# A change to a kernel

A Trainium2 kernel in raw Bass. Each change is traced through the code before it is run; then its result is given, and at the end why.

## The inputs

From the reference program:

~~~python
D_MODEL = 1024
BATCH = 1
SEQ = 1024
DEPTH = 1
N_MLA_HEADS = 4
MLA_NOPE_DIM = 64
MLA_ROPE_DIM = 32
MLA_QK_DIM = MLA_NOPE_DIM + MLA_ROPE_DIM
MLA_V_DIM = 64
MLA_Q_RANK = 384
MLA_KV_RANK = 256
MLA_WIDTH = N_MLA_HEADS * MLA_V_DIM
N_FOX_HEADS = 4
FOX_HEAD_DIM = 64
FOX_WIDTH = N_FOX_HEADS * FOX_HEAD_DIM
FOX_FORGET_BIAS_INIT = 3.0
S5_GROUPS = 16
S5_GROUP_CH = 16
S5_STATE = 64
S5_WIDTH = S5_GROUPS * S5_GROUP_CH
N_BRANCHES = 3
BRANCH_WIDTH = 256
D_FF = 2816
CONV_WIDTH = 3
Q_BLOCK = 128
ROPE_THETA = 10000.0
NORM_EPS = 1e-6
NEG_INF = -1e30
IN_WIDTHS = (MLA_Q_RANK, MLA_KV_RANK, MLA_ROPE_DIM,
             FOX_WIDTH, FOX_WIDTH, FOX_WIDTH, N_FOX_HEADS,
             S5_WIDTH, N_BRANCHES * D_MODEL)
D_IN = sum(IN_WIDTHS)
kernel_name = "hybrid_mla_fox_s5_gated_trunk"
~~~

The reference program's inputs, by name, type and shape:

~~~text
x: float32 [1, 1024, 1024]
positions: int32 [1, 1024]
attn_norm_g: float32 [1, 1024]
w_in: float32 [1, 1024, 4772]
q_lat_norm_g: float32 [1, 384]
w_uq: float32 [1, 384, 4, 96]
kv_lat_norm_g: float32 [1, 256]
w_ukv: float32 [1, 256, 4, 128]
mla_q_norm_g: float32 [1, 96]
mla_k_norm_g: float32 [1, 96]
fox_q_norm_g: float32 [1, 64]
fox_k_norm_g: float32 [1, 64]
fox_f_bias: float32 [1, 4]
s5_lambda_re: float32 [1, 16, 64]
s5_lambda_im: float32 [1, 16, 64]
s5_b_re: float32 [1, 16, 64, 16]
s5_b_im: float32 [1, 16, 64, 16]
s5_c_re: float32 [1, 16, 16, 64]
s5_c_im: float32 [1, 16, 16, 64]
s5_d: float32 [1, 16, 16]
s5_log_step: float32 [1, 16]
s5_w_glu: float32 [1, 256, 256]
s5_b_glu: float32 [1, 256]
w_branch: float32 [1, 3, 256, 1024]
w_out: float32 [1, 1024, 1024]
ffn_norm_g: float32 [1, 1024]
w_up: float32 [1, 1024, 5632]
ffn_conv_w: float32 [1, 3, 5632]
w_down: float32 [1, 2816, 1024]
~~~

## The kernel

This version passes the check below. Parts that the changes do not touch are left out, as marked.

~~~python
from contextlib import ExitStack
import math
import numpy as np
import concourse.bass as bass
from concourse import mybir
F32 = mybir.dt.float32
F32R = mybir.dt.float32r
BF16 = mybir.dt.bfloat16
I32 = mybir.dt.int32
ALU = mybir.AluOpType
ACT = mybir.ActivationFunctionType
AX = mybir.AxisListType
P = 128
T, D, KD = 1024, 1024, 8
TT = T // P
BANK = 512
# ... lines 17 to 20 left out
FH, FD = 4, 64
GR, GC, ST = 16, 16, 64
# ... lines 23 to 27 left out
KR = FD + 2 * FH + 2
# ... lines 29 to 61 left out
def setup(nc, ctx, ins):
# ... lines 63 to 76 left out
    m.R = m.sb("split_arena", [P, RW], F32R)
# ... lines 78 to 82 left out
    def split_in_f(name, off, n):
        return nc.alloc_sbuf_tensor_at(name, [P, n], F32R, offset=f_at + 4 * off)[:]
    m.plain_in_r, m.split_in_f = plain_in_r, split_in_f
    m.bf16_in_r = lambda name, off, n: nc.alloc_sbuf_tensor_at(name, [P, n], BF16, offset=r_at + 4 * off)[:]
    m.ident = m.sb("ident", [P, P])
# ... lines 88 to 98 left out
    m.ps = ctx.enter_context(nc.psum_tensor("ps", [P, 8, BANK], F32))
# ... lines 100 to 105 left out
    m.scr_act = nc.dram_tensor("scr_act", (FF // P, P, T), F32, kind="Internal").ap()
    m.scr_lat = nc.dram_tensor("scr_lat", (P, TT * 672), F32, kind="Internal").ap()
    return m
def f32(ap):
    return ap.bitcast(F32)
class NormAndTurn:
    def __init__(self, m, tag, gain, squares_to, scaled_to):
        self.m, self.gain, self.squares_to, self.scaled_to = m, gain, squares_to, scaled_to
        self.rows = cols(m.F, 0, TT, D)
# ... lines 115 to 146 left out
    def turn(self, pe, fills):
        for n in fills:
            half, k = divmod(n, KD)
            if k == 0:
                pe.wait_ge(self.scaled, 4 * half + 4)
            if n >= 4:
                pe.wait_ge(self.done, n - 3)
            for j in range(4):
                t = self.m.nc.tensor.transpose(self.m.ps[:, n % 4, j * P:(j + 1) * P],
                                               self.scaled_to[:, 4 * half + j, k * P:(k + 1) * P], self.m.ident[:])
            t.then_inc(self.turned, 1)
# ... lines 158 to 170 left out
def stage_load_norm_project(m):
# ... lines 172 to 272 left out
        at = 0
# ... lines 274 to 302 left out
        at = slice(t * ndim, (t + 1) * ndim)
# ... lines 304 to 356 left out
        for half in range(2):
# ... lines 358 to 408 left out
    def scalar(act):
# ... lines 410 to 412 left out
        at = 44
# ... lines 414 to 417 left out
        def split(c, half):
            if c == 0:
                act.wait_ge(raw_in[1], 16)
                src = raw[1]
            else:
                act.wait_ge(raw_in[half], (32, 80)[half])
                act.wait_ge(pair_mm, mm_of(5))
                src = quarter[half]
# ... lines 426 to 485 left out
        def pair():
# ... lines 487 to 531 left out
    def vector(dve):
        step = m.dve_step.on(dve)
        V = nc.vector
# ... lines 535 to 576 left out
        def split(c, half):
            dve.wait_ge(w_hi_done, FIRST_SPLITS if c == 0 else b_split(6) + 1 + half)
            src = raw[1] if c == 0 else quarter[half]
# ... lines 580 to 589 left out
        def first_sum():
            dve.wait_ge(nrm.done, 2 * KD)
            for cut, to in ((slice(0, 2), spare), (slice(2, 4), s_sum[1][:, 2:4])):
                step(V.tensor_tensor(to, a11[0][:, cut], a21[0][:, cut], ALU.subtract))
                step(V.tensor_tensor(to, to, a11[1][:, cut], ALU.add))
                ins = V.tensor_tensor(to, to, a21[1][:, cut], ALU.subtract)
# ... lines 596 to 636 left out
        def pair():
            low, high, whole = slice(0, 2), slice(2, 4), slice(0, 4)
# ... lines 639 to 750 left out
class GateFill:
# ... lines 752 to 756 left out
        at = 2 * KD * T
# ... lines 758 to 761 left out
        self.w_in, self.hi, self.lo, self.half_mm, self.out, self.stored = (
            m.lasting_sem(f"gate_{n}") for n in ("w_in", "hi", "lo", "mm", "out", "stored"))
        self.at = {"pe": 0, "act": 0}
# ... lines 765 to 785 left out
    def tensor(self, pe, n):
        m, nc = self.m, self.m.nc
        for i in range(self.at["pe"], self.at["pe"] + n):
# ... lines 789 to 797 left out
            src = (m.h_hi, m.h_lo, m.h_hi)[which]
# ... lines 799 to 857 left out
    hi = slice(VD * (h % 2), VD * (h % 2) + VD)
    lo = slice(VD - VD * (h % 2), 2 * VD - VD * (h % 2))
    return vv[h][:, :, hi], vv[h][:, :, lo]
class Attention:
# ... lines 862 to 880 left out
        self.at = {f: n for n, f in enumerate(fills)}
# ... lines 882 to 904 left out
    def turn(self, pe, f):
        nc, m, x = self.m.nc, self.m, self.fills[f]
        if f >= 2:
            pe.wait_ge(self.lo, f - 1)
        bank = m.ps[:, 4 + f % 2, :]
        if x[0] == "p":
            _, s, a, n = x
            for j in range(n):
                tr = nc.tensor.transpose(bank[:, j * P:(j + 1) * P], self.p_buf[s % 2][:, (a + j) * P:(a + j + 1) * P], m.ident[:])
        else:
            what, h, half = x
            if h == 0:
                self.ready(pe, what, half)
            elif self.rows_ready:
                self.rows_ready(pe, what, h)
            src = self.q_of if what == "q" else self.k_of
            for j in range(4):
                tr = nc.tensor.transpose(bank[0:self.kd, j * P:(j + 1) * P], src(h, 4 * half + j), m.ident[:])
        tr.then_inc(self.turned, 1)
# ... lines 924 to 948 left out
        first, second = self.kept_at(2 * p), self.kept_at(2 * p + 1)
# ... lines 950 to 998 left out
        what, h, half = x
        to = self.q_t if what == "q" else self.k_t
# ... lines 1001 to 1011 left out
        (hi, _), src = self.place(f)
        gain = self.gain["qk".index(x[0])] if self.gain and x[0] in "qk" else 1.0
        self.m.nc.scalar.activation(hi, src, ACT.Copy, scale=gain).then_inc(self.hi, 1)
# ... lines 1015 to 1025 left out
        h, half = divmod(g, 2)
# ... lines 1027 to 1030 left out
        h, half, main, other = self.out_rows(g)
# ... lines 1032 to 1036 left out
        h, half, _, _ = self.out_rows(g)
# ... lines 1038 to 1087 left out
        V = self.m.nc.vector
# ... lines 1089 to 1093 left out
        (hi, lo), src = self.place(f)
# ... lines 1095 to 1102 left out
        h, half, main, _ = self.out_rows(g)
# ... lines 1104 to 1107 left out
        h, half, _, _ = self.out_rows(g)
# ... lines 1109 to 1147 left out
class PairedScores(Attention):
# ... lines 1149 to 1154 left out
    def turn(self, pe, f):
        nc, m, x = self.m.nc, self.m, self.fills[f]
        if f >= 2:
            pe.wait_ge(self.lo, f - 1)
        bank = m.ps[:, 4 + f % 2, :]
        if x[0] == "p":
            _, s, a, n = x
            for j in range(n):
                tr = nc.tensor.transpose(bank[:, j * P:(j + 1) * P], self.p_buf[s % 2][:, (a + j) * P:(a + j + 1) * P], m.ident[:])
        else:
            what, h, half = x
            if h == 0:
                self.ready(pe, what, half)
            rows, first = (KR, 0) if what == "q" else (FD, FH)
            for j in range(4):
                tr = nc.tensor.transpose(bank[0:rows, j * P:(j + 1) * P], m.aug[:, 4 * half + j, first + h, 0:rows], m.ident[:])
        tr.then_inc(self.turned, 1)
# ... lines 1172 to 1181 left out
        keys, at = (i + 1) * P, slice(i * P, (i + 1) * P)
# ... lines 1183 to 1191 left out
    def place(self, f):
# ... lines 1193 to 1195 left out
        cut, bank = slice(x[2] * BANK, (x[2] + 1) * BANK), self.m.ps[:, 4 + f % 2, :]
# ... lines 1197 to 1209 left out
        (hi, _), src = self.place(f)
        gain = self.gain_of(f, KR if x[0] == "q" else FD)
        self.m.nc.scalar.activation(hi, src, ACT.Copy, scale=gain).then_inc(self.hi, 1)
# ... lines 1213 to 1222 left out
        (hi, lo), src = self.place(f)
# ... lines 1224 to 1230 left out
def stage_fox(m):
# ... lines 1232 to 1296 left out
    def tensor(pe):
        pe.wait_ge(m.fox_bias, 2)
        pe.wait_ge(m.fox_aug_ready, 1)
        for t in range(TT):
            tr = nc.tensor.transpose(m.ps[0:KR - FD, 1 + t // 4, t % 4 * P:(t % 4 + 1) * P], aug[:, t, FH, FD:KR], m.ident[:])
        tr.then_inc(bias_turned, 1)
# ... lines 1303 to 1314 left out
    V = nc.vector
# ... lines 1316 to 1318 left out
        step(V.scalar_tensor_tensor(out=ang, in0=turns, scalar=-part, in1=ang, op0=ALU.mult, op1=ALU.add))
    step(V.tensor_scalar(ang, ang, PI32, -PI32, ALU.min, ALU.max))
    step(V.scalar_tensor_tensor(out=absang, in0=ang, scalar=-1.0, in1=ang, op0=ALU.mult, op1=ALU.min))
    return V.tensor_scalar(absang, absang, math.pi / 2, None, ALU.add)
def stage_mla(m, proj, fox, fox_att):
# ... lines 1324 to 1336 left out
    kept = m.plain_in_r("mla_rope", W0 + 6 * T, 512)
# ... lines 1338 to 1358 left out
    pos_t_done, q_sq, k_sq, sq_read, rows, late_rows, tables_moved = (m.sem(f"mla_{n}") for n in (
# ... lines 1360 to 1367 left out
    def rows_ready(pe, what, h):
        if h == 1:
            pe.wait_ge(rows, 1 + "qk".index(what))
        else:
            pe.wait_ge(late_rows, 2 * (h - 2) + 1 + "qk".index(what))
    def scale(which, h, half, V=nc.vector, step=m.dve_step):
# ... lines 1374 to 1383 left out
    def rope(which, h, tiles, sn, cs, tmp, V=nc.vector, step=m.dve_step):
# ... lines 1385 to 1396 left out
    def later_head(pool, h):
        pool.wait_ge(tables_moved, 2)
        for which in (1, 0):
            scale(which, h, None, nc.gpsimd, m.pool_step)
            rope(which, h, slice(0, TT), *moved[0:2], moved[2:4], nc.gpsimd, m.pool_step).then_inc(late_rows, 1)
            pool.wait_ge(late_rows, 2 * (h - 2) + 2 - which)
    def later(dve, s, first):
# ... lines 1404 to 1408 left out
        for h, which, turned in LATER[s]:
            if turned:
                rope(which, h, slice(0, TT), kept_rope[:, 0], kept_rope[:, 1], [kept_tmp[:, i] for i in range(2)]).then_inc(rows, 1)
# ... lines 1412 to 1418 left out
    J = GR // 2
# ... lines 1420 to 1423 left out
    m.s5_rows_in, m.s5_c_in, m.s5_b_in = (m.lasting_sem(f"s5_{n}_in") for n in ("rows", "c", "b"))
# ... lines 1425 to 1545 left out
    def tensor(pe):
# ... lines 1547 to 1550 left out
        nc.tensor.transpose(m.ps[:, 5, 0:TT], pos8[0:TT, :], m.ident[0:TT, 0:TT]).then_inc(pos_t_done, 1)
        pe.wait_ge(fill.out, 2 * FOX_UNITS + 1)
        pe.wait_ge(fox_att.o_sum, 2 * FH)
        for f in range(10):
# ... lines 1555 to 1560 left out
            for j in range(4):
                tr = nc.tensor.transpose(m.ps[:, f % 4, j * P:(j + 1) * P], lat[:, 4 * half + j, r * P:(r + 1) * P], m.ident[:])
            tr.then_inc(filled, 1)
# ... lines 1564 to 1593 left out
        V = nc.vector
# ... lines 1595 to 1668 left out
def s5(m, past, mla_att):
    nc = m.nc
    J = GR // 2
# ... lines 1672 to 1692 left out
    at = [16640]
# ... lines 1694 to 1702 left out
    rows = m.s5_rows + [cols(m.F, 14848, P)[0:J]]
# ... lines 1704 to 1712 left out
    ps = m.ps
# ... lines 1714 to 1718 left out
        first = 8 * (bank % 2) + bank // 2
# ... lines 1720 to 1770 left out
    def scalar(act):
        A = nc.scalar.activation
# ... lines 1773 to 1775 left out
        A(stp, stp, ACT.Exp).then_inc(s["exp1"], 1)
# ... lines 1777 to 1780 left out
        A(e9, a9, ACT.Exp).then_inc(s["sc9"], 1)
        A(l_im, p9, ACT.Sin).then_inc(s["sc9"], 1)
        A(l_re, t9, ACT.Sin).then_inc(s["sc9"], 1)
        for n in range(4):
            f, e = divmod(n, 2)
            act.wait_ge(s["u_ps"], 2 * f + 2)
            A(u_t[:, 8 * f:8 * f + 8, HALF_ROWS[e]], ps[:, 2 + 2 * e + f, :].rearrange("p (g c) -> p g c", c=ST), ACT.Copy).then_inc(s["u_cp"], 1)
        fill.scalar(act, S5_FIRST_HALVES * HALF_UNIT - UNIT // 2 - HALF_UNIT)
        fill.copy_made(act)
        for n in range(4):
            i, e = divmod(n, 2)
            act.wait_ge(s["w_ps"], 2 * i + 2)
            A(w_t[i][:, :, HALF_ROWS[e]], ps[:, 4 + i + 2 * e, :].rearrange("p (j c) -> p j c", c=ST), ACT.Copy).then_inc(s["w_cp"], 1)
        act.wait_ge(s["tab_a"], 1)
        A(tab[1], tab[1], ACT.Sin).then_inc(s["tab_s"], 1)
        A(tab[0], tab[0], ACT.Sin).then_inc(s["tab_s"], 1)
        fill.scalar(act, S5_SECOND - S5_LAST)
        fill.copy_made(act)
        for n, f in enumerate(BANK_ORDER):
            act.wait_ge(s["y_ps"], 2 * (n // 2 + 1))
            dst = y[:, :, groups_of(f), :].rearrange("p s g h -> p g s h")
            A(dst, ps[:, 4 + f, :].rearrange("p (g s h) -> p g s h", g=4, s=CH), ACT.Gelu_apprx_tanh).then_inc(s["y_cp"], 1)
        fill.scalar(act, S5_LAST)
        fill.copy_made(act)
    def glu_scalar(act):
        A = nc.scalar.activation
        for f in range(5):
            if f < 4:
# ... lines 1809 to 1811 left out
                A(sg[f % 2], ps[:, 4 + f, :], ACT.Sigmoid, bias=m.b_glu[:, f // 2:f // 2 + 1]).then_inc(s["g_sg"], 1)
            if f:
                mt, half = divmod(f - 1, 2)
                act.wait_ge(s["g_y"], f)
                A(m.br_hi[:, 4 + mt, half * BANK:(half + 1) * BANK], y_out(f - 1), ACT.Copy).then_inc(s["g_hi"], 1)
    def tensor(pe, between):
        I = m.ident
# ... lines 1819 to 1822 left out
        for i in range(3):
            tr = nc.tensor.transpose(ps[:, 7, i * J:(i + 1) * J], rows[i], I[0:J, 0:J])
        tr.then_inc(s["row_t"], 1)
# ... lines 1826 to 1830 left out
        for g in range(GR):
            for e, r in enumerate(HALF_ROWS):
                tr = nc.tensor.transpose(ps[:, 2 + 2 * e + g // 8, g % 8 * ST:(g % 8 + 1) * ST], u[r, g].rearrange("p s h -> p (s h)"), I[r, r])
                if g % 8 == 7:
                    tr.then_inc(s["u_ps"], 1)
# ... lines 1836 to 1838 left out
        for n in range(2 * J):
            i, j = divmod(n, J)
            for e, r in enumerate(HALF_ROWS):
                tr = nc.tensor.transpose(ps[:, 4 + i + 2 * e, j * ST:(j + 1) * ST], w[i][r, j].rearrange("p s h -> p (s h)"), I[r, r])
                if j == J - 1:
                    tr.then_inc(s["w_ps"], 1)
# ... lines 1845 to 1847 left out
        for j in range(J):
            for i, mat in enumerate((m_re, m_im)):
                for g2, r in enumerate(HALF_ROWS):
                    bank, cut = bank_of(2 * j + g2)
# ... lines 1852 to 1866 left out
        for g in range(GR):
            bank, cut = bank_of(g)
            nc.tensor.matmul(ps[:, 4 + bank, cut], u_t[:, g, :], toep[:, g, :], start=(cut.start == 0), stop=False, skip_group_check=True)
        pe.wait_ge(s["s_rdy"], 1)
        for j in range(J):
            for i, mat in enumerate((m_re, m_im)):
                for g2, r in enumerate(HALF_ROWS):
                    bank, cut = bank_of(2 * j + g2)
# ... lines 1875 to 1880 left out
        for mt in range(2):
            for st in range(CH):
                for e, r in enumerate(HALF_ROWS):
                    tr = nc.tensor.transpose(ps[:, 4 + 2 * mt + e, st * ST:(st + 1) * ST], y[r, st, 8 * mt:8 * mt + 8, :].rearrange("p g h -> p (g h)"), I[r, r])
                    if st == CH - 1:
                        tr.then_inc(s["yt_ps"], 1)
# ... lines 1887 to 1896 left out
    def vector(dve):
        step = m.dve_step.on(dve)
        V = nc.vector
        TTo, TS, STT = V.tensor_tensor, V.tensor_scalar, V.scalar_tensor_tensor
        dve.wait_ge(m.s5_rows_in, 48)
        V.tensor_copy(rows[2].rearrange("j (g p) -> j g p", g=2),
# ... lines 1903 to 1968 left out
        step(V.tensor_reduce(mask16, m.ident[:].rearrange("p (a h) -> p h a", h=GC), AX.X, ALU.add))
# ... lines 1970 to 1975 left out
        for n, f in enumerate(BANK_ORDER):
            dve.wait_ge(s["k_ps"], 2 * (n // 2 + 1))
            o = kk[:, groups_of(f), :]
            src = ps[:, f, :].rearrange("p (g n) -> p g n", g=4)
            step(V.tensor_copy(o[:, :, GC:], src[:, :, GC:]))
            TTo(o[:, :, 0:GC], src[:, :, 0:GC], dmat[:, groups_of(f), :], ALU.add).then_inc(s["k_cp"], 1)
# ... lines 1982 to 2014 left out
        for f in range(4):
            mt, half = divmod(f, 2)
# ... lines 2017 to 2020 left out
        for f in range(5):
            if f < 4:
                dve.wait_ge(s["g_sg"], f + 1)
                cut = slice(f % 2 * BANK, (f % 2 + 1) * BANK)
                TTo(y_out(f), y_t[:, f // 2].rearrange("p c s -> p (c s)")[:, cut], sg[f % 2], ALU.mult).then_inc(s["g_y"], 1)
            if f:
                mt, half = divmod(f - 1, 2)
                cut = slice(half * BANK, (half + 1) * BANK)
# ... lines 2029 to 2035 left out
class UpProjection:
# ... lines 2037 to 2039 left out
    HK = KD // 2
    PAIRS = FF // P
    def __init__(self, m):
        self.m = m
        HK, HT = self.HK, BANK
        blk = lambda b: m.R[:, b * T:b * T + HT]
        late = lambda b: m.R[:, b * T + HT:(b + 1) * T]
# ... lines 2047 to 2054 stand in the diff
        self.conv = [cols(m.F, (2 + i) * T, T) for i in range(2)]
        self.gated = [cols(m.F, (4 + i) * T, T) for i in range(2)]
        self.w_in = [m.sem(f"up_in{i}") for i in range(2)]
        self.hi = {j: m.sem(f"up_w{j}_hi") for j in range(1, 8)}
        self.lo = {j: m.sem(f"up_w{j}_lo") for j in range(1, 8)}
# ... lines 2060 to 2066 left out
        self.src = m.ins["w_up"][0].rearrange("(h k p) n -> p h k n", p=P, h=2)
        self.mids = 0
    def bank(self, name, i):
        return self.m.ps[:, self.BANK_OF[name][i % 2], :]
    def load(self, sp, i):
        for g in range(2):
            at = g * FF + i * P
            sp.dma_start(self.raw[i % 2][:, g], self.src[:, :, :, at:at + P]).then_inc(self.w_in[i % 2], 16)
# ... lines 2075 to 2088 left out
    def copy_p1(self, act, i):
# ... lines 2090 to 2092 left out
        self.m.nc.scalar.activation(self.p1, self.bank("a", i), ACT.Copy).then_inc(self.p1_out, 1)
    def copy_u2(self, act, i):
# ... lines 2095 to 2097 left out
        self.m.nc.scalar.activation(self.u2, self.bank("a", i), ACT.Copy).then_inc(self.u2_out, 1)
    def copy_p7(self, act, i):
# ... lines 2100 to 2102 left out
        self.m.nc.scalar.activation(self.p7, self.bank("c", i), ACT.Copy).then_inc(self.p7_out, 1)
    def copy_u4(self, act, i):
# ... lines 2105 to 2107 left out
        self.m.nc.scalar.activation(self.u4, self.bank("a", i), ACT.Copy).then_inc(self.u4_out, 1)
    def copy_c12(self, act, i):
# ... lines 2110 to 2112 left out
        self.m.nc.scalar.activation(self.up[0][:, BANK:], self.bank("a", i), ACT.Copy).then_inc(self.c12, 1)
    def tap(self, j, g, i):
        at = 44 * j + g * self.PAIRS + i
# ... lines 2116 to 2133 left out
        V, raw = self.m.nc.vector, self.raw[i % 2]
# ... lines 2135 to 2138 left out
        V.scalar_tensor_tensor(out=self.s[0], in0=raw[:, 1, 0], scalar=-1.0, in1=raw[:, 1, 1], op0=ALU.mult, op1=ALU.subtract).then_inc(self.s_done[1], 1)
        dve.wait_ge(self.s_done[1], i + 1)
        V.scalar_tensor_tensor(out=self.s[1], in0=self.s[0], scalar=-1.0, in1=raw[:, 0, 0], op0=ALU.mult, op1=ALU.subtract).then_inc(self.s_done[2], 1)
    def weight_sums_second(self, dve, i):
        V, raw = self.m.nc.vector, self.raw[i % 2]
# ... lines 2144 to 2149 left out
    def add_c11(self, dve, i):
# ... lines 2151 to 2154 left out
        self.m.nc.vector.tensor_tensor(self.up[0][:, 0:BANK], self.bank("b", i), self.p1, ALU.add).then_inc(self.c11, 1)
    def add_c21(self, dve, i):
        dve.wait_ge(self.mm[4], i + 1)
        dve.wait_ge(self.u2_out, i + 1)
        self.m.nc.vector.tensor_tensor(self.up[1][:, 0:BANK], self.bank("c", i), self.u2, ALU.add).then_inc(self.c21, 1)
# ... lines 2160 to 2166 left out
        up, c = self.up[g], self.conv[g]
        V = self.m.nc.vector
        dve.wait_ge((self.scaled_g, self.scaled_v)[g], i + 1)
        V.scalar_tensor_tensor(out=c[:, 1:], in0=up[:, 0:T - 1], scalar=self.tap(1, g, i), in1=c[:, 1:], op0=ALU.mult, op1=ALU.add).then_inc(self.mid, 1)
        self.mids += 1
        dve.wait_ge(self.mid, self.mids)
        V.scalar_tensor_tensor(out=c[:, 2:], in0=up[:, 0:T - 2], scalar=self.tap(0, g, i), in1=c[:, 2:], op0=ALU.mult,
                               op1=ALU.add).then_inc((self.conv_g, self.conv_v)[g], 1)
# ... lines 2175 to 2180 left out
    def product(self, pe, j, i, parts=range(HK)):
# ... lines 2182 to 2188 left out
        o = self.bank(self.SUMS[j], i)
# ... lines 2190 to 2195 left out
class DownProjection:
# ... lines 2197 to 2206 left out
        self.m, self.up = m, up
# ... lines 2208 to 2211 left out
        self.at = {"a21": 0, "b12": H, "b22": 2 * H, "a11": 3 * H, "b11": 4 * H, "a22": 5 * H}
# ... lines 2213 to 2217 left out
        self.hi, self.lo, self.mm, self.summed, self.copied, self.added, self.last, self.saved = (
            m.sem(f"down_{n}") for n in ("hi", "lo", "mm", "summed", "copied", "added", "last", "saved"))
# ... lines 2220 to 2224 left out
        for what, first, per, count in (("s3", 19, 2, C), ("t3", 20, 2, C), ("t2", 28, 2, C), ("s2", 29, 2, C), ("t4", 41, 1, HF),
                                        ("s1", 50, 2, C), ("t1", 51, 2, C), ("s4", 63, 1, HF)):
# ... lines 2227 to 2234 left out
    def pair(self, n):
        j, k = self.ORDER[n // self.HF], n % self.HF
        at = {x: y + k * BANK for x, y in self.at.items()}
# ... lines 2238 to 2254 left out
    def load_slot(self, sp, j, k):
# ... lines 2256 to 2259 left out
        to = self.all[:, self.slot(j, k):self.slot(j, k) + BANK]
# ... lines 2261 to 2264 left out
        src = self.m.scr_act[f][:, 0:BANK] if features else self.m.ins["w_down"][0, f * P:(f + 1) * P, 0:BANK]
        sp.dma_start(to, src).then_inc(self.slot_in[self.slot_number(j, k)], 16)
# ... lines 2267 to 2272 left out
        to = [self.chunk(name, c)[:, 0:n * BANK].rearrange("p (f n) -> p f n", n=BANK) for name in ("a21", "b12")]
        sp.dma_start(to[0], self.m.scr_act[f:f + n, :, 0:BANK].rearrange("f p t -> p f t")).then_inc(self.wide_in[c][0], 16)
        sp.dma_start(to[1], self.m.ins["w_down"][0, f * P:(f + n) * P, 0:BANK].rearrange("(f p) n -> p f n", p=P)).then_inc(self.wide_in[c][0], 16)
    def load_chunk(self, sp, name, c):
        half, other = int(name[1 if name[0] == "b" else 2]) - 1, int(name[2 if name[0] == "b" else 1]) - 1
        f, n = half * self.HF + 2 * c, min(2, self.HF - 2 * c)
        cut = slice(other * BANK, (other + 1) * BANK)
        if name[0] == "a":
            src = self.m.scr_act[f:f + n, :, cut].rearrange("f p t -> p f t")
        else:
            src = self.m.ins["w_down"][0, f * P:(f + n) * P, cut].rearrange("(f p) n -> p f n", p=P)
        sp.dma_start(self.chunk(name, c).rearrange("p (f n) -> p f n", n=BANK), src).then_inc(self.res_in[c], 16)
# ... lines 2285 to 2305 left out
        to = self.m.ins["out"][0, r * BANK:(r + 1) * BANK, c * BANK:(c + 1) * BANK].rearrange("(t p) n -> p t n", p=P)
# ... lines 2307 to 2310 left out
    def split_hi(self, act, n):
# ... lines 2312 to 2327 left out
        self.m.nc.scalar.activation(self.hi_of[n % 3], self.pair(n)[0], ACT.Copy).then_inc(self.hi, 1)
# ... lines 2329 to 2339 left out
    def split_lo(self, dve, n):
        dve.wait_ge(self.hi, n + 1)
        self.m.nc.vector.tensor_tensor(self.lo_of[n % 3], self.pair(n)[0], f32(self.hi_of[n % 3]), ALU.subtract).then_inc(self.lo, 1)
    def sum(self, dve, what, c):
        V, Q = self.m.nc.vector, self.chunk
        last = min(2 * c + 1, self.HF - 1)
        if what == "s3":
            dve.wait_ge(self.res_in[c], 16 + 80)
            dve.wait_ge(self.lo, self.step_of(1, last) + 1)
            ins = V.tensor_tensor(Q("a11", c), Q("a11", c), Q("a21", c), ALU.subtract)
        elif what == "t3":
            dve.wait_ge(self.res_in[c], 16 + 80)
            ins = V.tensor_tensor(Q("b12", c), Q("b22", c), Q("b12", c), ALU.subtract)
        elif what == "t2":
            dve.wait_ge(self.summed, self.made["t3", c])
            dve.wait_ge(self.lo, self.step_of(1, last) + 1)
            ins = V.tensor_tensor(Q("b11", c), Q("b12", c), Q("b11", c), ALU.add)
        elif what == "s2":
            dve.wait_ge(self.res_in[c], 16 + 96)
            dve.wait_ge(self.lo, self.step_of(7, last) + 1)
            ins = V.tensor_tensor(Q("a11", c), Q("a22", c), Q("a11", c), ALU.subtract)
        elif what == "s1":
            dve.wait_ge(self.summed, self.made["s3", c])
            ins = V.tensor_tensor(Q("a21", c), Q("a21", c), Q("a22", c), ALU.add)
        elif what == "t1":
            dve.wait_ge(self.summed, self.made["t4", last])
            dve.wait_ge(self.lo, self.step_of(6, last) + 1)
            ins = V.tensor_tensor(Q("b11", c), Q("b22", c), Q("b11", c), ALU.subtract)
        else:
            j, name = {"t4": (4, "b11"), "s4": (3, "a11")}[what]
            dve.wait_ge(self.slot_in[self.slot_number(j, c)], self.slot_full(j, c))
            dve.wait_ge(self.summed, self.made["t2" if what == "t4" else "s2", c // 2])
            slot = self.all[:, self.slot(j, c):self.slot(j, c) + BANK]
            other = self.at[name] + c * BANK
            ins = V.tensor_tensor(slot, slot, self.all[:, other:other + BANK], ALU.subtract)
# ... lines 2375 to 2415 left out
    def step(self, pe, n):
# ... lines 2417 to 2431 left out
        i = self.pair(n)[1]
        (a_hi, b_hi), (a_lo, b_lo) = ((h[n % 3][:, i, :], h[n % 3][:, 1 - i, :]) for h in (self.hi_of, self.lo_of))
        for t in range(4):
            cut = slice(t * P, (t + 1) * P)
# ... lines 2436 to 2443 left out
def stage_s5_combine_out_ffn(m, mla, mla_att):
    nc, ps = m.nc, m.ps
# ... lines 2446 to 2450 left out
    rows = cols(m.F, 0, TT, D)
# ... lines 2452 to 2460 left out
    wo_hi = [cols(m.R, A1 + 2 * k * D if k < 2 else A0 + 2 * (k - 2) * D, D) for k in range(KD)]
    wo_lo = [cols(m.R, (A1 + 2 * k * D if k < 2 else A0 + 2 * (k - 2) * D) + D, D) for k in range(KD)]
    w_at = ((KD - 1) * T, (KD - 1) * T + 4 * P, (2 * KD - 1) * T)
    w_hi = [cols(m.R, at, 2, P) for at in w_at]
    w_lo = [cols(m.R, at + 2 * P, 2, P) for at in w_at]
# ... lines 2466 to 2504 left out
    def project(pe, it, u):
        n = u % NB
        hi, lo = w_hi[u % DEEP], w_lo[u % DEEP]
        after(pe, lo_done, it * UNITS + u + 1)
        after(pe, mul_done, it * UNITS + u - (DEEP - 1))
        for k in range(2):
            for w, src in ((hi, m.br_hi), (hi, m.br_lo), (lo, m.br_hi)):
                for half in range(2):
                    cut = slice(half * BANK, (half + 1) * BANK)
                    mm = nc.tensor.matmul(proj_ps[u % DEEP][:, cut], w[:, k, :], src[:, 2 * n + k, cut], start=(k == 0 and w is hi and src is m.br_hi),
# ... lines 2515 to 2527 left out
    up = UpProjection(m)
    row_trips = [m.sem(f"row_trips{t}") for t in range(TT)]
    down = DownProjection(m, up, row_trips)
    HK = UpProjection.HK
# ... lines 2532 to 2534 left out
    sq_done, ms_done, rstd_done, scaled, ffn_turned, ffn_hi, ffn_lo, gain_in, k0_mm = (
        m.sem(f"ffnn_{n}") for n in ("sq", "ms", "rstd", "scaled", "turned", "hi", "lo", "gain_in", "k0_mm"))
    row_sum = {j: m.sem(f"ffnn_t{j}") for j in (2, 3)}
    kept, t1_made, t4_made = (m.sem(f"ffnn_{n}") for n in ("kept", "t1_made", "t4_made"))
    gain_row = [m.F[:, 14848:14848 + D].rearrange("p (k f) -> p k f", f=P),
                m.plain_in_r("ffnn_gain", 0, KD * T).rearrange("p (k t) -> p k t", t=T)[:, :, 4 * P:5 * P]]
    left, right = slice(0, BANK), slice(BANK, D)
    t3_row = cols(m.F, 16896, 4, BANK)
    b22_row, t2_row = rows[:, 4:8, right], rows[:, 0:4, left]
    TURNS = ((3, b22_row), (7, t3_row), (6, t2_row))
    SUM_OF = {7: 3, 6: 2}
    turned_as = {j: n for n, (j, _) in enumerate(TURNS)}
# ... lines 2547 to 2552 stand in the diff
        @block.sync
        def _(sp):
            mla.sync(sp)
            branch.sync(sp, lambda sp: [load_raw(sp, 0, u) for u in range(READY)])
# ... lines 2557 to 2578 left out
            sp.dma_start(rows, m.ins["x"][0].rearrange("(i p) d -> p i d", p=P)).then_inc(x_in, 16)
# ... lines 2580 to 2583 left out
            for t in range(TT):
# ... lines 2585 to 2588 left out
                sp.dma_start(m.scr_x[t * P:(t + 1) * P, :], rows[:, t, :]).then_inc(row_trips[t], 16)
# ... lines 2590 to 2592 left out
            sp.wait_ge(ffn_turned, KD + 4 * (turned_as[7] + 1))
# ... lines 2594 to 2641 left out
        def _(act):
# ... lines 2643 to 2650 left out
            A = nc.scalar.activation
            def merged_hi(d, u):
                after(act, sum_done, d + 1)
                A(m.R[:, bass.ds(d * T, T)], total[u // NB % 2], ACT.Copy).then_inc(mg_hi, 1)
            def out_split(k):
                act.wait_ge(wo_in[slot[k]], 16 * (1 + sum(slot[j] == slot[k] for j in range(k))))
                A(wo_hi[k], wo_raw[slot[k]], ACT.Copy).then_inc(wo_hi_done, 1)
# ... lines 2658 to 2675 left out
                out_split(k)
            def square(t):
                act.wait_ge(x_add, 2 * t + 2)
                if t == 0:
# ... lines 2680 to 2711 stand in the diff
            act.wait_ge(out_mm, TT)
            for j in (1, 2, 5, 6, 4):
                up.split_hi(act, j, 0)
            square(4)
            for k in range(HK):
                first_half_hi(k)
            square(5)
            for k in range(HK, KD):
                first_half_hi(k)
# ... lines 2721 to 2723 left out
            for k in range(HK):
                keep_b21(k)
# ... lines 2726 to 2728 left out
            for k in range(HK):
                keep_b22(k)
# ... lines 2731 to 2733 left out
            for k in range(HK):
                keep_t2(k)
            t1_high(0)
            up.copy_p7(act, 0)
            for k in range(1, HK):
                t1_high(k)
# ... lines 2740 to 2789 left out
        def _(dve):
# ... lines 2791 to 2799 left out
            def merged_lo(d, u):
                after(dve, mg_hi, d + 1)
                V.tensor_tensor(m.R[:, bass.ds(d * T + KD * T, T)], total[u // NB % 2], f32(m.R[:, bass.ds(d * T, T)]),
# ... lines 2803 to 2826 left out
            def residual(n):
                t, half = divmod(n, 2)
                dve.wait_ge(out_mm, n + 1)
                r = rows[:, t, half * BANK:(half + 1) * BANK]
# ... lines 2831 to 2834 left out
            def scale(t):
# ... lines 2836 to 2839 left out
                r = rows[:, t, :].rearrange("p (k f) -> p k f", f=P)
                V.scalar_tensor_tensor(out=r, in0=r, scalar=rstd[:, t:t + 1], in1=gain_row[t // 4], op0=ALU.mult, op1=ALU.mult).then_inc(scaled, 1)
            def row_sums(t):
                dve.wait_ge(scaled, t + 5)
                if t == 0:
                    dve.wait_ge(ffn_turned, KD)
                    dve.wait_ge(up.lo[4], 1)
                b11, b12, b22 = rows[:, t, left], rows[:, t + 4, left], rows[:, t + 4, right]
                V.tensor_tensor(t3_row[:, t, :], b22, b12, ALU.subtract).then_inc(row_sum[3], 1)
# ... lines 2849 to 2867 stand in the diff
                V.tensor_tensor(lo, b21_t[k], f32(hi), ALU.subtract).then_inc(ffn_lo, 1)
            def b22_low(k):
# ... lines 2870 to 2879 stand in the diff
                mean(t)
            for t in range(4):
                scale(t)
            residual(8), residual(9)
# ... lines 2884 to 2892 left out
            for k in range(HK):
                first_half_lo(k)
# ... lines 2895 to 2897 left out
            for k in range(HK, KD):
                first_half_lo(k)
# ... lines 2900 to 2919 left out
            for k in range(HK - 1):
                make_t1(k)
            t1_low(0)
            make_t1(HK - 1)
            for k in range(1, HK):
                t1_low(k)
# ... lines 2926 to 2983 left out
        def _(pool):
# ... lines 2985 to 2995 left out
            body(ITERS - 1, last=True)
            m.pool_step.on(pool)
            m.pool_step(nc.gpsimd.memset(expo, -0.5))
            for t in range(TT):
# ... lines 3000 to 3007 stand in the diff
            mla.tensor(pe)
            branch.tensor(pe, lambda pe: project(pe, 0, 0))
            project(pe, 0, 1)
            pe.wait_ge(s5_done["g_lo"], 4)
# ... lines 3012 to 3016 left out
            def out_product(n, k):
                t, half = divmod(n, 2)
                o, cut = ps[:, OUT_BANK[n], :], slice(half * BANK, (half + 1) * BANK)
                hi, lo = (a[:, k, t * P:(t + 1) * P] for a in (m.h_hi, m.h_lo))
                nc.tensor.matmul(o, hi, wo_hi[k][:, cut], start=(k == 0), stop=False)
                nc.tensor.matmul(o, hi, wo_lo[k][:, cut], start=False, stop=False)
                mm = nc.tensor.matmul(o, lo, wo_hi[k][:, cut], start=False, stop=(k == KD - 1))
                if k == KD - 1:
# ... lines 3025 to 3057 stand in the diff
            for k in range(KD):
                pe.wait_ge(mg_lo, k + 1)
                pe.wait_ge(wo_lo_done, k + 1)
                for n in (6, 7, 0, 1, 2, 3, 4, 5) if k == 0 else range(8):
                    if k == 0 and n in (0, 2, 4):
                        pe.wait_ge(mul_done, ALL - 2 + n // 2)
                    out_product(n, k)
            for n in range(8, 2 * TT):
                pe.wait_ge(x_add, n - 7 if n < 12 else n - 3)
# ... lines 3067 to 3075 stand in the diff
            up.product(pe, 2, 0)
            turn_rows(3)
            up.product(pe, 1, 1, range(2))
            turn_rows(7)
            up.product(pe, 1, 1, range(2, HK))
# ... lines 3081 to 3083 left out
            pe.wait_ge(ffn_lo, KD + HK * split_as[5] + 1)
# ... lines 3085 to 3121 left out
~~~

## The check

Each version is built for the chip and then run in the instruction-level simulator with its race detector on. The run must end, and the outputs must be finite and agree with the reference within bounds. A version can fail by a data race, a semaphore race, a deadlock, NaN or inf, wrong values, a read of memory that it has not written, or a refusal by the build. The simulator fills memory that was never written with NaN and refuses most reads of bytes that still belong to an earlier tile. The race detector takes semaphore waits and drains, with what follows from them, as order. Queue order serves between TensorE's matmuls and transposes, except in the row-tile case below; on another engine it does not order a compute instruction's write after an earlier compute instruction's read, whatever the distance. It also counts as data races, when nothing orders them, two engines on one PSUM bank and 32-partition quadrant, reads included; two matmuls from different row tiles of one tiling mode into one bank and quadrant; and two Pool instructions in which different Q7 cores both read or both write the same 16 partitions, the cores being counted from each operand's start partition. A wait on an engine's compute instruction covers its earlier compute instructions. Most reads of SBUF or PSUM bytes last written under another tensor's name are refused, padding included.

## Change 1, to the kernel above

~~~diff
--- before.py
+++ after.py
@@ -2047,8 +2047,14 @@
         self.w = {j: tuple(blk(2 * (j - 1) + i).rearrange("p (k f) -> p k f", f=P) for i in range(2)) for j in range(1, 8)}
         self.s = [m.plain_in_r(f"up_s{b}", b * T, HT).rearrange("p (k f) -> p k f", f=P) for b in (14, 15)]
         own = lambda arena, at: [tuple(arena[:, at + i * T + e * HT:at + i * T + (e + 1) * HT] for e in range(2)) for i in range(HK)]
-        self.h = {1: own(m.split_in_f("up_b11", 8192, 4 * T), 0), 2: own(m.split_in_f("up_b21", 12288, 4 * T), 0), 6: own(m.R, 16384), 7: own(m.R, 20480), 4: own(m.R, 24576),
+        b11, b21 = m.split_in_f("up_b11", 8192, 4 * T), m.split_in_f("up_b21", 12288, 4 * T)
+        self.h = {1: own(b11, 0), 2: own(b21, 0), 6: own(m.R, 16384), 7: own(m.R, 20480), 4: own(m.R, 24576),
                   3: [(late(i), late(4 + i)) for i in range(HK)], 5: [(late(8 + i), late(12 + i)) for i in range(HK)]}
+        halves = lambda arena, at, first: [arena[:, at + 2 * p * T:at + (2 * p + 2) * T].rearrange("p (a t) -> p a t", t=T)[:, :, first:first + HT].rearrange(
+            "p a (j q) -> p a j q", q=P)[:, :, :, 64 * e:64 * e + 64] for p in range(HK // 2) for e in range(2)]
+        whole = lambda arena, at: (halves(arena, at, 0), halves(arena, at, HT))
+        self.h_halves = {1: whole(b11, 0), 2: whole(b21, 0),
+                         6: whole(m.R, 16384), 7: whole(m.R, 20480), 5: (halves(m.R, 8 * T, HT), halves(m.R, 12 * T, HT))}
         self.raw = [cols(m.F, 16896, 2, 2, HK, P), cols(m.plain_in_r("up_raw1", 28672, 2 * T), 0, 2, 2, HK, P)]
         self.p1, self.u2, self.p7, self.u4 = (m.plain_in_r(f"up_part{i}", 30720 + i * HT, HT) for i in range(4))
         self.up = [cols(m.F, i * T, T) for i in range(2)]
@@ -2547,6 +2553,12 @@
     split_as = {7: 0, 6: 1, 5: 2, 4: 3, 3: 4}
     kept_as = {"b21": 0, "b22": 1, "t2": 2}
     t2_t, b21_t, b22_t = ([rows[:, 4 * i:4 * i + 4, at + k * P:at + (k + 1) * P] for k in range(HK)] for i, at in ((0, 0), (0, BANK), (1, BANK)))
+    b21_halves, b22_halves, t2_halves = ([rows[:, 4 * i:4 * i + 4, at + 2 * p * P:at + (2 * p + 2) * P].rearrange("p t (a q) -> p a t q", a=2)[:, :, :, 64 * e:64 * e + 64]
+                                          for p in range(HK // 2) for e in range(2)] for i, at in ((0, BANK), (1, BANK), (0, 0)))
+    def half_bank(n):
+        return ps[:, 4 + n % 4, :].rearrange("p (a t q) -> p a t q", a=2, t=4)
+    def both(n):
+        return n // 2 * 2 + 2
     def by_tile(ap):
         return ap.rearrange("p (t q) -> p t q", q=P)
     with nc.Block() as block:
@@ -2680,32 +2692,31 @@
                     act.wait_ge(wo_lo_done, KD)
                 A(junk, rows[:, t, :], ACT.Square, accum_out=ssq[:, t:t + 1]).then_inc(sq_done, 1)
                 act.wait_ge(sq_done, t + 1)
-            def first_half_hi(k):
-                act.wait_ge(ffn_turned, k + 1)
-                A(up.h[1 + k // HK][k % HK][0], ps[:, 4 + k % 4, :], ACT.Copy).then_inc(ffn_hi, 1)
+            def first_half_hi(n):
+                act.wait_ge(ffn_turned, both(n))
+                A(up.h_halves[1 + n // HK][0][n % HK], half_bank(n), ACT.Copy).then_inc(ffn_hi, 1)
             def turned_hi(j):
-                for k in range(HK):
-                    f = HK * turned_as[j] + k
-                    act.wait_ge(ffn_turned, KD + f + 1)
-                    A(up.h[j][k][0], ps[:, 4 + k, :], ACT.Copy).then_inc(ffn_hi, 1)
-            def keep_b21(k):
-                act.wait_ge(ffn_lo, HK + k + 1)
-                A(b21_t[k], by_tile(ps[:, 4 + k, :]), ACT.Copy).then_inc(kept, 1)
-            def keep_b22(k):
+                for n in range(HK):
+                    act.wait_ge(ffn_turned, KD + HK * turned_as[j] + both(n))
+                    A(up.h_halves[j][0][n], half_bank(n), ACT.Copy).then_inc(ffn_hi, 1)
+            def keep_b21(n):
+                act.wait_ge(ffn_lo, HK + n + 1)
+                A(b21_halves[n], half_bank(n), ACT.Copy).then_inc(kept, 1)
+            def keep_b22(n):
                 act.wait_ge(row_sum[3], 4)
-                act.wait_ge(ffn_turned, KD + HK * turned_as[3] + k + 1)
-                A(b22_t[k], by_tile(ps[:, 4 + k, :]), ACT.Copy).then_inc(kept, 1)
-            def keep_t2(k):
-                act.wait_ge(ffn_lo, KD + HK * split_as[6] + k + 1)
-                A(t2_t[k], by_tile(ps[:, 4 + k, :]), ACT.Copy).then_inc(kept, 1)
-            def t1_high(k):
-                act.wait_ge(t1_made, k + 1)
-                A(up.h[5][k][0], ps[:, 4 + k, :], ACT.Copy).then_inc(ffn_hi, 1)
+                act.wait_ge(ffn_turned, KD + HK * turned_as[3] + both(n))
+                A(b22_halves[n], half_bank(n), ACT.Copy).then_inc(kept, 1)
+            def keep_t2(n):
+                act.wait_ge(ffn_lo, KD + HK * split_as[6] + n + 1)
+                A(t2_halves[n], half_bank(n), ACT.Copy).then_inc(kept, 1)
+            def t1_high(n):
+                act.wait_ge(t1_made, n + 1)
+                A(up.h_halves[5][0][n], half_bank(n), ACT.Copy).then_inc(ffn_hi, 1)
             def t4_high(k):
                 act.wait_ge(t4_made, k + 1)
                 A(by_tile(up.h[4][k][0]), b21_t[k], ACT.Copy).then_inc(ffn_hi, 1)
             def b22_high(k):
-                act.wait_ge(kept, HK * kept_as["b22"] + k + 1)
+                act.wait_ge(kept, HK * kept_as["b22"] + both(k))
                 A(by_tile(up.h[3][k][0]), b22_t[k], ACT.Copy).then_inc(ffn_hi, 1)
             for t in range(4):
                 square(t)
@@ -2849,19 +2860,18 @@
                 dve.wait_ge(row_sum[3], t + 1)
                 V.tensor_tensor(b11, t3_row[:, t, :], b11, ALU.add).then_inc(row_sum[2], 1)
             def turned_lo(j):
-                for k in range(HK):
-                    hi, lo = up.h[j][k]
-                    dve.wait_ge(ffn_hi, KD + HK * split_as[j] + k + 1)
-                    V.tensor_tensor(lo, ps[:, 4 + k, :], f32(hi), ALU.subtract).then_inc(ffn_lo, 1)
-            def make_t1(k):
-                dve.wait_ge(kept, HK * kept_as["t2"] + k + 1)
-                dve.wait_ge(kept, HK * kept_as["b22"] + k + 1)
-                bank = by_tile(ps[:, 4 + k, :])
-                V.tensor_tensor(bank, bank, b22_t[k], ALU.subtract).then_inc(t1_made, 1)
-            def t1_low(k):
-                hi, lo = up.h[5][k]
-                dve.wait_ge(ffn_hi, KD + HK * split_as[5] + k + 1)
-                V.tensor_tensor(lo, ps[:, 4 + k, :], f32(hi), ALU.subtract).then_inc(ffn_lo, 1)
+                for n in range(HK):
+                    hi, lo = (a[n] for a in up.h_halves[j])
+                    dve.wait_ge(ffn_hi, KD + HK * split_as[j] + n + 1)
+                    V.tensor_tensor(lo, half_bank(n), f32(hi), ALU.subtract).then_inc(ffn_lo, 1)
+            def make_t1(n):
+                dve.wait_ge(kept, HK * kept_as["t2"] + n + 1)
+                dve.wait_ge(kept, HK * kept_as["b22"] + n + 1)
+                V.tensor_tensor(half_bank(n), half_bank(n), b22_halves[n], ALU.subtract).then_inc(t1_made, 1)
+            def t1_low(n):
+                hi, lo = (a[n] for a in up.h_halves[5])
+                dve.wait_ge(ffn_hi, KD + HK * split_as[5] + n + 1)
+                V.tensor_tensor(lo, half_bank(n), f32(hi), ALU.subtract).then_inc(ffn_lo, 1)
             def t4_low(k):
                 hi, lo = (by_tile(a) for a in up.h[4][k])
                 dve.wait_ge(ffn_hi, KD + HK * split_as[4] + k + 1)
@@ -2870,10 +2880,10 @@
                 hi, lo = (by_tile(a) for a in up.h[3][k])
                 dve.wait_ge(ffn_hi, KD + HK * split_as[3] + k + 1)
                 V.tensor_tensor(lo, b22_t[k], f32(hi), ALU.subtract).then_inc(ffn_lo, 1)
-            def first_half_lo(k):
-                hi, lo = up.h[1 + k // HK][k % HK]
-                dve.wait_ge(ffn_hi, k + 1)
-                V.tensor_tensor(lo, ps[:, 4 + k % 4, :], f32(hi), ALU.subtract).then_inc(ffn_lo, 1)
+            def first_half_lo(n):
+                hi, lo = (a[n % HK] for a in up.h_halves[1 + n // HK])
+                dve.wait_ge(ffn_hi, n + 1)
+                V.tensor_tensor(lo, half_bank(n), f32(hi), ALU.subtract).then_inc(ffn_lo, 1)
             for n in range(8):
                 residual(n)
             for t in range(4):
@@ -3000,8 +3010,8 @@
                 pool.wait_ge(ms_done, t + 1)
                 nc.gpsimd.tensor_tensor(rstd[:, t:t + 1], ssq[:, t:t + 1], expo[:, t:t + 1], ALU.pow).then_inc(rstd_done, 1)
             for k in range(HK):
-                pool.wait_ge(kept, HK * kept_as["b21"] + k + 1)
-                pool.wait_ge(kept, HK * kept_as["t2"] + k + 1)
+                pool.wait_ge(kept, HK * kept_as["b21"] + both(k))
+                pool.wait_ge(kept, HK * kept_as["t2"] + both(k))
                 nc.gpsimd.tensor_tensor(b21_t[k], b21_t[k], t2_t[k], ALU.subtract).then_inc(t4_made, 1)
         @block.tensor
         def _(pe):
@@ -3025,33 +3035,36 @@
                     mm.then_inc(out_mm, 1)
                 elif k == 0 and n == 2 * TT - 1:
                     mm.then_inc(k0_mm, 1)
-            def turn(k, half, bank):
-                for j in range(4):
-                    tr = nc.tensor.transpose(ps[:, bank, j * P:(j + 1) * P], rows[:, 4 * half + j, k * P:(k + 1) * P], m.ident[:])
-                return tr
-            def turn_first_half(ks):
+            def turn_pair(pair, src):
+                for i in range(8):
+                    a, t = divmod(i, 4)
+                    k = 2 * pair + a
+                    for e in range(2):
+                        r, bank = slice(64 * e, 64 * e + 64), 4 + 2 * (pair % 2) + e
+                        tr = nc.tensor.transpose(ps[:, bank, 64 * i:64 * i + 64], src[r, t, k * P:(k + 1) * P], m.ident[r, r])
+                        if i == 7:
+                            tr.then_inc(ffn_turned, 1)
+            def turn_first_half(pairs):
                 pe.wait_ge(scaled, 4)
                 pe.wait_ge(x_add, 8)
-                for k in ks:
-                    if k >= 4:
-                        pe.wait_ge(ffn_lo, k - 3)
-                    turn(k, 0, 4 + k % 4).then_inc(ffn_turned, 1)
+                for pair in pairs:
+                    if pair >= 2:
+                        pe.wait_ge(ffn_lo, 2 * pair - 2)
+                    turn_pair(pair, rows[:, 0:4, :])
             def turn_rows(j):
                 n, src = turned_as[j], TURNS[turned_as[j]][1]
                 if j == 3:
                     pe.wait_ge(scaled, TT)
                 else:
                     pe.wait_ge(row_sum[SUM_OF[j]], 4)
-                for k in range(HK):
+                for pair in range(HK // 2):
                     if j == 3:
-                        pe.wait_ge(kept, HK * kept_as["b21"] + k + 1)
+                        pe.wait_ge(kept, HK * kept_as["b21"] + 2 * pair + 2)
                     if j == 7:
-                        pe.wait_ge(kept, HK * kept_as["b22"] + k + 1)
+                        pe.wait_ge(kept, HK * kept_as["b22"] + 2 * pair + 2)
                     if j == 6:
-                        pe.wait_ge(ffn_lo, KD + HK * split_as[7] + k + 1)
-                    for t in range(4):
-                        tr = nc.tensor.transpose(ps[:, 4 + k, t * P:(t + 1) * P], src[:, t, k * P:(k + 1) * P], m.ident[:])
-                    tr.then_inc(ffn_turned, 1)
+                        pe.wait_ge(ffn_lo, KD + HK * split_as[7] + 2 * pair + 2)
+                    turn_pair(pair, src)
             def first_product(j):
                 pe.wait_ge(ffn_lo, KD + HK * (split_as[j] + 1))
                 up.product(pe, j, 0)
@@ -3067,9 +3080,9 @@
                 for k in range(KD):
                     out_product(n, k)
                 if n == 10:
-                    turn_first_half(range(HK))
+                    turn_first_half(range(HK // 2))
                 if n == 11:
-                    turn_first_half(range(HK, KD))
+                    turn_first_half(range(HK // 2, HK))
             pe.wait_ge(ffn_lo, KD)
             pe.wait_ge(x_add, 14)
             up.product(pe, 1, 0)
~~~

### Trace

1. The hunks, in order.
- `UpProjection.__init__`: names `b11`, `b21`; adds `h_halves` for j = 1, 2, 5, 6, 7, views [p, a, j, 64] of the arenas of `self.h`.
- New views `b21_halves`, `b22_halves`, `t2_halves` of `rows`; `half_bank(n)` on bank 4 + n%4; `both(n) = n//2*2 + 2`.
- ScalarE: the hi copies and keeps use the half views; waits on `ffn_turned` and `kept` become `both(n)`.
- VectorE: `turned_lo`, `make_t1`, `t1_low` use the half views; wait values unchanged.
- `first_half_lo`: half views; wait `ffn_hi >= n + 1`.
- Pool: waits on `kept` become `both(k)`.
- TensorE: `turn_pair` issues 64-row transposes into banks 4 + 2·(pair%2) + e; waits on `ffn_lo` and `kept` go per pair.
- Call sites: pairs 0, 1 at n = 10, pairs 2, 3 at n = 11.

2. What lands in each bank? `src[r, t, k*P:(k+1)*P]` is [64, 128] and `m.ident[r, r]` is the identity block on the same partitions, 0 or 64 onward. The output `ps[:, bank, 64*i:64*i+64]` is [128, 64]. Trip i = 0: a = 0, t = 0, columns 0–63. Trip i = 5: a = 1, t = 1, columns 320–383. Trip i = 7: columns 448–511. Column = 256a + 64t + q, which is `"p (a t q)"` with a = 2, t = 4. Bank 4 + 2·(pair%2) + e holds token half e of features k = 2·pair + a. The S5 line `u[r, g]... I[r, r]` has the same operand form, and the Trainium skill, "TensorE: Matmul & The Clock Gate", allows row positions 0 and 64 where they match the operands' start partitions, as here.

3. Do the destinations match? List index n = 2p + e, read with bank 4 + n%4, so pair%2 = p and e agree. `halves(arena, at, first)` addresses at + (2p+a)·T + first + 128j + 64e + q. `own` places hi of k at at + k·T and lo at at + k·T + HT, so `whole` gives both. For j = 5: hi was `late(8+i)` = (8+i)·T + HT, lo `late(12+i)`; `halves(m.R, 8*T, HT)` and `halves(m.R, 12*T, HT)` reproduce these. For first half n = 4..7, pair 2, 3 gives k = 4..7, which is `h[2][0..3]`. `b21_halves[n]` addresses `rows[t, BANK + (2p+a)·128 + 64e + q]`, the bytes of `b21_t[2p+a]`. `b11` and `b21` are still allocated once each, so names are unchanged. Four-dim operands with 64-element runs start at partition 0. Values agree.

4. Two row tiles into one bank? e = 0 goes only to banks 4, 6 and e = 1 only to 5, 7, in every pair. Each reuse of a bank is by the same row tile. Closed among the transposes.

5. Full-array matmuls beside them. Pair 0 follows `out_product(10, ·)`; `pe.wait_ge(x_add, 8)` frees the banks of n = 0..7 as before. The check's conflict concerns row tiles of one tiling mode, and the out products use 128 rows. `OUT_BANK` and `BANK_OF` are left out. The waits `ffn_lo >= KD` and `x_add >= n - 3` before later products are untouched.

6. Counts on `ffn_turned`. Each pair increments twice, at i = 7: first for e = 0, then e = 1. First half gives 8 = KD; each `turn_rows` gives 4. The sync wait `KD + 4*(turned_as[7]+1)` = 16 and `row_sums` wait KD still name group ends. Can increments from two row tiles arrive swapped? The TensorE page states that matmuls complete in program order. `both(n)` gives 2, 2, 4, 4, 6, 6, 8, 8; `turned_hi` and `keep_b22` give KD + 4·m + 2 or 4. All even, needing both increments of the pair.

7. Can value 2 be met by pair 0's e = 0 plus pair 1's e = 0, with pair 0's e = 1 outstanding? No wait stands between pair 0 and pair 1 in `turn_first_half` (`pair >= 2` only). The check states that a wait on an engine's compute instruction covers its earlier compute instructions, and the increments sit on one queue in order e0, e1, e0, e1. The second increment is pair 0's e = 1 last transpose, which follows every transpose of both banks in that pair. S5's `u_ps` has the same order with no wait between: increments at g = 7 and 15, waits `2*f + 2`. On the printed rule value 2 covers banks 4 and 5; this stays the softest point.

8. Reuse of banks, first half. Pair 2 writes banks 4, 5 and waits `ffn_lo >= 2`: `first_half_lo(0)`, `(1)` done, each after its hi copy through `ffn_hi >= n + 1`. Pair 3 waits 4, freeing banks 6, 7. No cycle: lo 0..3 need only pairs 0, 1, issued at n = 10. VectorE issues `residual(8), residual(9)` before these; lines 2884–2892 and 2895–2897 are left out. The old code at n = 11 already required `ffn_lo >= 4` before n = 12, so TensorE needs nothing later than before.

9. Reuse in `turn_rows`. j = 3: pair 0 waits `kept >= 2`, pair 1 `kept >= 4`; `keep_b21(n)` is the last reader of bank 4 + n and itself waits `ffn_lo >= HK + n + 1`. j = 7: `kept >= 6, 8`, the `keep_b22` copies. j = 6: `ffn_lo >= 10, 12`, `turned_lo(7)` n = 0..3. Each pair's two banks are released.

10. `keep_b22(n)` overwrites `rows[4:8, right]`, the source of `turn_rows(3)`. It writes columns of k = 2p, 2p+1 in all partitions, read by both row tiles of pair p; `ffn_turned >= KD + both(n)` covers both. `row_sum[3] >= 4` covers VectorE's reads. `keep_b21` writes `rows[0:4, right]`, read by pairs 2, 3: chain `ffn_lo >= 5 + n` → `ffn_hi` → `ffn_turned >= both(4 + n)` = 6, 6, 8, 8. `keep_t2`: `ffn_lo >= 13 + n` → `turned_hi(6)` → `both(n)`. All ordered.

11. Readers of whole k tiles. `b22_high(k)` needs both halves: `kept >= 4 + both(k)`. Pool: `b21` and `t2` at `both(k)`, values 10, 10, 12, 12 for t2. `t4_high`, `t4_low`, `b22_low` follow through `t4_made` and `ffn_hi`. `make_t1(n)` reads only `b22_halves[n]` and bank 4 + n, after `kept >= 9 + n`. `t1_high(n)` and `t1_low(n)` chain on `t1_made`, `ffn_hi`; one engine per bank at a time.

12. Partial waits by TensorE on `h`. `first_product` waits the whole group. The line `pe.wait_ge(ffn_lo, KD + HK*split_as[5] + 1)` = 17 is unchanged: it now means `t1_low(0)`, half e = 0 of k = 0, 1 and bank 4 released. If what follows reads `h[5][0]` whole, half e = 1 is unordered; if it reuses bank 4, the wait suffices. The order `t1_low(0)` before `make_t1(HK-1)` and `up.copy_p7` after `t1_high(0)` fits a bank release, since n = 0 is still bank 4. Lines 3085 onward are left out.

13. Forecast. Layouts match, row tiles keep separate banks, and every printed wait covers its pair. The riskiest new access is ScalarE's read of a bank written by one row tile while the other runs, closed by `act.wait_ge(ffn_turned, both(n))`. The wait at 17 cannot be settled from the printed lines. A pass is expected; a data race is the next most likely outcome.

Verdict before the run: it passes the check (chance of passing: 77 in 100).

### Result

The version passed the check. It also gave the right result on a Trainium2 chip.

## Why change 1 passed

A near version read memory that it had not written, or went out of bounds:

~~~text
RuntimeError: Attempt to read data for sbuf tensor up_b11_70 (id: 38) accessed memory that's potentially conflicting with
  - up_b11_halves_72 (line 84, 
~~~

From that version to this one:

~~~diff
--- before.py
+++ after.py
@@ -2048,10 +2048,11 @@
         self.s = [m.plain_in_r(f"up_s{b}", b * T, HT).rearrange("p (k f) -> p k f", f=P) for b in (14, 15)]
         own = lambda arena, at: [tuple(arena[:, at + i * T + e * HT:at + i * T + (e + 1) * HT] for e in range(2)) for i in range(HK)]
-        self.h = {1: own(m.split_in_f("up_b11", 8192, 4 * T), 0), 2: own(m.split_in_f("up_b21", 12288, 4 * T), 0), 6: own(m.R, 16384), 7: own(m.R, 20480), 4: own(m.R, 24576),
+        b11, b21 = m.split_in_f("up_b11", 8192, 4 * T), m.split_in_f("up_b21", 12288, 4 * T)
+        self.h = {1: own(b11, 0), 2: own(b21, 0), 6: own(m.R, 16384), 7: own(m.R, 20480), 4: own(m.R, 24576),
                   3: [(late(i), late(4 + i)) for i in range(HK)], 5: [(late(8 + i), late(12 + i)) for i in range(HK)]}
         halves = lambda arena, at, first: [arena[:, at + 2 * p * T:at + (2 * p + 2) * T].rearrange("p (a t) -> p a t", t=T)[:, :, first:first + HT].rearrange(
             "p a (j q) -> p a j q", q=P)[:, :, :, 64 * e:64 * e + 64] for p in range(HK // 2) for e in range(2)]
         whole = lambda arena, at: (halves(arena, at, 0), halves(arena, at, HT))
-        self.h_halves = {1: whole(m.split_in_f("up_b11_halves", 8192, 4 * T), 0), 2: whole(m.split_in_f("up_b21_halves", 12288, 4 * T), 0),
+        self.h_halves = {1: whole(b11, 0), 2: whole(b21, 0),
                          6: whole(m.R, 16384), 7: whole(m.R, 20480), 5: (halves(m.R, 8 * T, HT), halves(m.R, 12 * T, HT))}
         self.raw = [cols(m.F, 16896, 2, 2, HK, P), cols(m.plain_in_r("up_raw1", 28672, 2 * T), 0, 2, 2, HK, P)]
~~~

The change is most fragile where the new half views meet the old whole views. `first_half_hi` and `first_half_lo` now write through `up.h_halves[1]` and `[2]`, while `self.h[1]` and `self.h[2]` remain the whole views. The check's rule, seen in the message, decides it: most reads of SBUF bytes last written under another tensor's name are refused.

`b11, b21 = m.split_in_f("up_b11", 8192, 4 * T), ...` allocates each arena once, and `own(b11, 0)` and `whole(b11, 0)` both slice it. Writer and reader share one name.

The near version called `m.split_in_f("up_b11_halves", 8192, 4 * T)`, a second tensor at the same offset. The halves were written as `up_b11_halves_72` and the read of `up_b11_70` was refused. The reader is likely `up.product(pe, 1, 0)`, whose operand lines are not printed. Both names cover the same addresses, so the refusal is likely bookkeeping; no chip run of that version is shown.

The other risks close in code. `bank = 4 + 2 * (pair % 2) + e` keeps each row tile in its own banks. `both(n)` waits for both increments of a pair, and also for both halves of `b22_t[k]`, `b21_t[k]` and `t2_t[k]`.

The trace in hindsight. The forecast was right. Step 3 decided it: "`b11` and `b21` are still allocated once each", with steps 4, 6 and 11 closing the bank and wait risks. The waits recount as written: 16; 2, 4; 6, 8; 10, 12; 13 + n; 10, 10, 12, 12; 17.

Step 5 rested on left-out lines (`OUT_BANK`, `BANK_OF`), step 8 on the unprinted VectorE order, and step 12 guessed a bank release behind the wait at 17. The pass settles that the detector finds no race at that wait and accepts value 2 of `ffn_turned` as covering banks 4 and 5 (step 7). What follows the wait at 17 stays unprinted.

To carry over. When a change adds a second view of an SBUF region placed with `alloc_sbuf_tensor_at`, check that the new writers and the old readers slice the same tensor object, not two names at one offset. When one tile's transposes are split over two row tiles, check that each has its own PSUM bank, or that a wait or an explicit drain orders them, and that readers of the whole tile wait for both halves.
